# A change to a kernel

A Trainium2 kernel in raw Bass. Each change is traced through the code before it is run; then its result is given, and at the end why.

## The inputs

From the reference program:

~~~python
D_MODEL = 1024
BATCH = 1
SEQ = 256
DEPTH = 1
RET_HEADS = 8
RET_DK = 64
RET_DV = 128
DN_HEADS = 8
DN_DK = 128
DN_DV = 128
CHUNK = 128
SHORT_CONV = 4
FFN_CONV = 3
D_FF = 2816
ROPE_BASE = 10000.0
EPS = 1e-6
GN_EPS = 1e-5
RET_QK = RET_HEADS * RET_DK
RET_V = RET_HEADS * RET_DV
DN_QK = DN_HEADS * DN_DK
DN_V = DN_HEADS * DN_DV
SPLITS = (RET_QK, RET_QK, RET_V, RET_V, DN_QK, DN_QK, DN_V, DN_V, DN_HEADS, DN_HEADS, D_MODEL, D_MODEL)
D_IN = sum(SPLITS)
DN_CONV_CH = 2 * DN_QK + DN_V
DEPTH_2 = 2
N_META = 16
N_MIXERS = 2
EXPAND = 2
D_INNER = EXPAND * D_MODEL
RMS_EPS = 1e-6
N_RWKV_LAYERS = (DEPTH_2 + 1) // 2
N_MLA_LAYERS = DEPTH_2 // 2
RWKV_HEAD = 64
RWKV_HEADS = D_INNER // RWKV_HEAD
DECAY_LORA = 64
AAA_LORA = 64
RWKV_WIDTHS = (D_INNER, D_INNER, D_INNER, D_INNER, DECAY_LORA, AAA_LORA)
N_LERP = len(RWKV_WIDTHS)
RWKV_IN = sum(RWKV_WIDTHS)
GN_EPS_2 = 64e-5
MLA_HEADS = 16
QK_NOPE = 128
QK_ROPE = 64
V_HEAD = 128
Q_LORA = 512
KV_LORA = 256
Q_BLOCK = 128
def setup_inputs(seed=0):
    out = dict(first_inputs(seed))
    for name, value in second_inputs(seed + 1).items():
        if name != "x":
            out[name + "_2"] = value
    return out
def setup_inputs(seed=0):
    import zlib
    import numpy as np
    out = dict(_drawn_inputs(seed))
    spreads = {}
    factors = {'ffn_conv_b': 3.617,
     'rwkv_k_k_2': 3.21,
     'rwkv_ln_w_2': 2.977,
     'mla_q_norm_2': 5.043,
     'mla_kv_norm_2': 3.786,
     'rwkv_ln_b_2': 3.705}
    for name, (base, spread) in spreads.items():
        noise = np.random.default_rng([zlib.crc32(name.encode()), seed]).standard_normal(out[name].shape)
        drawn = base * np.exp(spread * noise) if base else spread * noise
        out[name] = __import__('jax').numpy.asarray(drawn.astype(out[name].dtype))
    for name, factor in factors.items():
        out[name] = (out[name] * factor).astype(out[name].dtype)
    return out
~~~

## The kernel

This version passes the check below. Parts that the changes do not touch are left out, as marked.

~~~python
from contextlib import ExitStack
import numpy as np
import concourse.bass as bass
from concourse import mybir
F32 = mybir.dt.float32
F32R = mybir.dt.float32r
ALU = mybir.AluOpType
ACT = mybir.ActivationFunctionType
AX_X = mybir.AxisListType.X
P = 128
D = 1024
DT = D // P
T1 = 256
# ... lines 14 to 17 left out
DFF = 2816
FT = DFF // P
# ... lines 20 to 27 left out
EPS = 1e-6
GN_EPS = 1e-5
GN_EPS_2 = 64e-5
# ... lines 31 to 35 left out
FFN_END = 2064 + (FT + DT) * T1
# ... lines 37 to 44 left out
MLA_CKV, MLA_ROPE, MLA_G = 512, 768, 832
def weight_order():
    def tile(w, k, m, off=0):
        return (w, k * P, [(off + m * P, P)])
    def outs(w, off, ms, kt):
        return [tile(w, k, m, off) for m in ms for k in range(kt)]
    def wide(w, k, off):
        return [(w, k * P, [(off + j * P, P)]) for j in range(4)]
    order = []
    for off, n in ((O_RQ, 4), (O_RK, 4)):
        order += outs("w_in", off, range(n), DT)
    for g in range(2):
        for k in range(DT):
            order += wide("w_in", k, O_RV + 512 * g)
# ... lines 59 to 65 stand in the diff
    order += outs("w_down", 0, range(8), FT)
    order += [("rwkv_w_in_2", k * P, [(RW_WLO, P)]) for k in range(DT)]
    for p in range(PAIRS):
        for off in (INNER, 0, 2 * INNER, RW_G):
            order += outs("rwkv_w_in_2", off, [p], DT)
    for m, k0, k1 in OUT_PIECES:
        order += [tile("rwkv_w_out_2", k, t) for k in range(k0, k1) for t in m]
    order += outs("mla_w_in_2", MLA_CKV, range(2), DT)
    order += [("mla_w_in_2", k * P, [(MLA_ROPE, 64), (MLA_ROPE, 64)]) for k in range(DT)]
    order += outs("mla_w_in_2", 0, range(4), DT)
    for g in range(4):
        for k in range(2):
            order += [("mla_w_kv_up_2", k * P, [((4 * g + j) * 256 + 128, P)]) for j in range(4)]
    for h in range(AH):
        if h % 2 == 0:
            order += [("mla_w_q_up_2", k * P, [(h * 192 + 128, 64), (h * 192 + 320, 64)]) for k in range(4)]
        order += [("mla_w_q_up_2", k * P, [(h * 192, P)]) for k in range(4)]
        order += [("mla_w_kv_up_2", k * P, [(h * 256, P)]) for k in range(2)]
        order += outs("mla_w_in_2", MLA_G, [h], DT)
    order += outs("mla_w_out_2", 0, range(8), IT)
    return order
# ... lines 87 to 125 left out
    return sum(RET_FILL[x] for x in names[:names.index(slot) + 1])
NBLOCKS = len(weight_order())
NCHUNKS = -(-NBLOCKS // CB)
VECTORS = [("g_mix", 8), ("ret_norm_g", 8), ("dn_conv_w", 96), ("dn_norm_g", 1), ("g_ffn", 8),
           ("ffn_conv_w", 132), ("ffn_conv_b", 44), ("g_final", 8), ("norm_pre_2", 16), ("norm_post_2", 16),
           ("rwkv_mu_2", 48), ("rwkv_w0_2", 16), ("rwkv_a0_2", 16), ("rwkv_k_k_2", 16), ("rwkv_k_a_2", 16),
           ("rwkv_r_k_2", 16), ("rwkv_ln_w_2", 16), ("rwkv_ln_b_2", 16), ("mla_q_norm_2", 4),
           ("mla_kv_norm_2", 2), ("a_log", 1), ("dt_bias", 1)]
VOFF, _at = {}, 0
for _name, _n in VECTORS:
    VOFF[_name] = _at
    _at += _n
NVEC = _at
def constants():
# ... lines 140 to 146 stand in the diff
    out["ones64"] = half * 1.0
    out["mean64"] = half / 64
    out["center64"] = np.eye(P) - half / 64
    out["perm"] = ((i ^ 32) == j) * 1.0
    out["strict"] = (i > j) * 1.0
    out["causal"] = (i >= j) * 1.0
    out["pair"] = -1.0 * ((i == j + 1) & (i % 2 == 1))
    out["pmask"], out["pmask0"] = pair_masks()
    sel = np.zeros((P, H1, P))
    for h in range(H1):
        sel[h, h] = 1
    out["sel"] = sel.reshape(P, -1)
    for name, n in (("mask_rw", P), ("mask_rw0", META)):
        m = np.zeros((P, 4, n))
# ... lines 161 to 166 left out
    out["reset"] = np.broadcast_to(~np.isin(np.arange(T2), starts) * 1.0, (P, T2))
# ... lines 168 to 187 left out
    return np.concatenate(large, axis=1) * 1.0, np.concatenate(small, axis=1) * 1.0
# ... lines 189 to 200 left out
def build(nc, xT, metaT, wstream, vecs, consts, decays, wdbda, wlora, outT):
    ctx = ExitStack()
    with ctx:
# ... lines 204 to 206 left out
        def S(name):
            if name not in sems:
                sems[name] = ctx.enter_context(nc.semaphore(name))
            return sems[name]
# ... lines 211 to 216 left out
        sq = sb("sq", [P, DT, T2])
# ... lines 218 to 220 left out
            arena = over_arena.enter_context(nc.sbuf_tensor("arena", [P, ARENA], F32))
# ... lines 222 to 231 left out
        with ExitStack() as over_arena:
# ... lines 233 to 235 left out
            prod_hi, prod_lo = part("prod_hi", [P, FT, T1]), part("prod_lo", [P, FT, T1])
# ... lines 237 to 256 left out
        dz, gr, gd = area(0, 8, T1), area(2048, 8, T1), area(4096, 8, T1)
        conv = area(6216, 24, T1)
# ... lines 259 to 261 left out
        qk = sq[:, :, 0:T1]
# ... lines 263 to 299 left out
        prod = area(2064, FT, T1)
# ... lines 301 to 320 left out
        sqf = sq[:, :, :].rearrange("p a b -> p (a b)")
# ... lines 322 to 362 left out
        bank = [ctx.enter_context(nc.psum_tensor(f"bank{i}", [P, 512], F32)) for i in range(8)]
# ... lines 364 to 367 left out
        def eps_col(i):
            return con[:, COFF["eps"] + i:COFF["eps"] + i + 1]
# ... lines 370 to 395 left out
        ffn_units = (2 * FT * DT + DT * FT) // UB
# ... lines 397 to 404 left out
        def down_units(b):
            return min(first_units + 2 * FT + 3 + FT * (b + 1) // UB, ffn_end)
# ... lines 407 to 409 left out
        def unit_used(i):
            if end_of_unit[i] is not None:
                return S("proj_done"), end_of_unit[i]
# ... lines 413 to 418 left out
        def split_lo(engine, ops, i, signal):
# ... lines 420 to 422 left out
            ops.tensor_tensor(lo, whole, hi.bitcast(F32), ALU.subtract).then_inc(S(signal), 1)
        @block.sync
        def _(sp):
# ... lines 426 to 429 left out
            for c in range(NCHUNKS):
# ... lines 431 to 434 left out
                elif c >= SLOTS:
                    sp.wait_ge(S("proj_done"), last_reader[c - SLOTS])
                sp.dma_start(ring[:, (c % SLOTS) * CB * P:(c % SLOTS + 1) * CB * P], wstream[c])\
                  .then_inc(loaded[c % SLOTS], 16)
                if c in (16, 384 // CB + SLOTS):
# ... lines 440 to 443 left out
                    else:
                        sp.wait_ge(S("proj_done"), 44)
# ... lines 446 to 454 left out
        def _(pe):
# ... lines 456 to 458 left out
            def weights(width=1):
                b = blk[0]
                c = b // CB
                if c > seen[0]:
                    seen[0] = c
                    pe.wait_ge(loaded[c % SLOTS], 16 * (c // SLOTS + 1))
                at = (b % (CB * SLOTS)) * P
                blk[0] += width
                return ring[:, at:at + width * P]
            def free_bank():
                if pn[0] >= 2:
                    pe.wait_ge(S("proj_taken"), pn[0] - 1)
                b = bank[pn[0] % 2]
                pn[0] += 1
                return b
            def project(rhs, kt, T, signal=None, base=0):
                b = free_bank()
                for k in range(kt):
                    if signal is not None:
                        pe.wait_ge(S(signal), base + k + 1)
                    ins = nc.tensor.matmul(b[:, 0:T], weights(), rhs(k), start=k == 0, stop=k == kt - 1)
                ins.then_inc(S("proj_done"), 1)
            def project_split(x_hi, x_lo, kt, signal=None, base=0, T=T1):
                b = free_bank()
                for k in range(kt):
                    j = (blk[0] - unit_start[0]) % UB
                    i = unit_at[blk[0] - j]
                    if j == 0:
                        pe.wait_ge(S(("w_lo_even", "w_lo_odd")[i % 2]), i // 2 + 1)
                    blk[0] += 1
                    if signal is not None:
                        pe.wait_ge(S(signal), base + k + 1)
                    hi, lo = [x[:, j * P:(j + 1) * P] for x in unit(i)[1:3]]
                    nc.tensor.matmul(b[:, 0:T], hi, x_hi[:, k, :], start=k == 0, stop=False)
                    nc.tensor.matmul(b[:, 0:T], hi, x_lo[:, k, :], start=False, stop=False)
                    ins = nc.tensor.matmul(b[:, 0:T], lo, x_hi[:, k, :], start=False, stop=k == kt - 1)
                    if j == UB - 1 and k != kt - 1:
                        ins.then_inc(S("unit_used"), 1)
                ins.then_inc(S("proj_done"), 1)
            def project_tokens(lhs, kt, spans):
                b0 = blk[0]
                for t, (a, n) in enumerate(spans):
                    blk[0] = b0
                    b = free_bank()
                    for k in range(kt):
                        ins = nc.tensor.matmul(b[0:n, :], lhs(k)[:, a:a + n], weights(4), start=k == 0, stop=k == kt - 1)
                    ins.then_inc(S("proj_done"), 1)
            squares = [0]
            def sum_tile(t, nt, T, slot=0):
                squares[0] += 1
                pe.wait_ge(S("norm_sq"), squares[0])
                ins = nc.tensor.matmul(bank[2][:, 0:T], C("ones"), sq[:, slot + t, 0:T], start=t == 0, stop=t == nt - 1)
                if t == nt - 1:
                    ins.then_inc(S("norm_sum"), 1)
# ... lines 513 to 522 stand in the diff
            norm(DT, T1)
            uT = lambda k: u[:, k, 0:T1]
            for m in range(8):
                project_split(in_hi, in_lo, DT, None if m else "u_lo_ready")
            project_tokens(uT, DT, [(0, P), (P, P)])
            pe.wait_ge(S("con_loaded"), 16)
            for b in range(8):
                ins = nc.tensor.matmul(bank[3 + b // 2][:, (b % 2) * T1:(b % 2 + 1) * T1], C("perm"), qkraw[:, b, :],
                                       start=True, stop=True)
            ins.then_inc(S("swapped"), 1)
            project_tokens(uT, DT, [(0, P), (P, P)])
            for _m in range(24):
                project_split(in_hi, in_lo, DT)
            pe.wait_ge(S("wdb_loaded"), 16)
            for j in range(2):
# ... lines 538 to 541 left out
            for _m in range(8):
                project_split(in_hi, in_lo, DT)
# ... lines 544 to 554 left out
            def ret_fill(slot):
                while ret_filled[0] < ret_fill_end(slot):
                    k = ret_filled[0] % DT
                    if k == 0:
                        ret_current[0] = free_bank()
                    ins = nc.tensor.matmul(ret_current[0][:, 0:T1], weights(), uT(k), start=k == 0, stop=k == DT - 1)
                    if k == DT - 1:
                        ins.then_inc(S("proj_done"), 1)
# ... lines 563 to 601 left out
            def dn_fill(upto):
                while dn_filled[0] < upto:
                    j, k = divmod(dn_filled[0], DT)
                    if k == 0:
                        if j == 8:
                            pe.wait_ge(S("ret_gated"), 1)
                        dn_current[0] = free_bank()
                    x = u[:, k, 0:T1] if j < 8 else ro[:, k, :]
                    ins = nc.tensor.matmul(dn_current[0][:, 0:T1], weights(), x, start=k == 0, stop=k == DT - 1)
                    if k == DT - 1:
                        ins.then_inc(S("proj_done"), 1)
                    dn_filled[0] += 1
            def dn_begin(g):
# ... lines 615 to 620 left out
                for m, hd, t in dn_tiles(g):
                    ins = nc.tensor.matmul(bank[4][:, m * P:(m + 1) * P], conv[:, hd, t], conv[:, hd, t], start=True, stop=True)
# ... lines 623 to 625 left out
            def dn_grams(g):
                for m, hd, t in dn_tiles(g):
                    nc.tensor.matmul(bank[5][:, m * P:(m + 1) * P], conv[:, hd, t], conv[:, 8 + hd, t], start=True, stop=True)
                for m, hd, t in dn_tiles(g):
                    nc.tensor.transpose(bank[6][:, m * P:(m + 1) * P], conv[:, 16 + hd, t], C("ident"))
                for m, hd, t in dn_tiles(g):
                    ins = nc.tensor.transpose(bank[7][:, m * P:(m + 1) * P], conv[:, hd, t], C("ident"))
# ... lines 633 to 636 left out
            for g in range(4):
# ... lines 638 to 684 left out
                for i in range(2):
                    nc.tensor.matmul(bank[4][:, i * P:(i + 1) * P], Ud[:, 2 * i + 1, :], vb[:, 2 * i + 1, :], start=True, stop=False)
                    ins = nc.tensor.matmul(bank[4][:, i * P:(i + 1) * P], w1T[:, i, :], S1[:, i, :], start=False, stop=True)
                ins.then_inc(S("dn_v1"), 1)
                dn_fill(dn_fill_end(g, "v1"))
                pe.wait_ge(S("dn_v1_taken"), g + 1)
                pe.wait_ge(S("dn_e_ready"), g + 1)
                for i in range(2):
                    nc.tensor.matmul(bank[5][:, i * T1:i * T1 + P], vn0[:, i, :], attn[:, 2 * i, :], start=True, stop=True)
                    nc.tensor.matmul(bank[5][:, i * T1 + P:(i + 1) * T1], S1[:, i, :], qd[:, i, :], start=True, stop=False)
                    ins = nc.tensor.matmul(bank[5][:, i * T1 + P:(i + 1) * T1], vn1[:, i, :], attn[:, 2 * i + 1, :],
                                           start=False, stop=True)
                ins.then_inc(S("dn_o"), 1)
                if g < 3:
# ... lines 699 to 715 stand in the diff
            pe.wait_ge(S("lerped"), 1)
            b = free_bank()
            wb = []
            for k in range(DT):
                wb.append(weights())
                for j in range(2):
                    ins = nc.tensor.matmul(b[64 * j:64 * j + 64, 0:T2], wb[k][:, 64 * j:64 * j + 64], xs_wa[:, j, k, :],
                                           start=k == 0, stop=k == DT - 1)
            ins.then_inc(S("proj_done"), 1)
            filled = [0]
            current = [None]
            def fill(upto):
                while filled[0] < upto:
                    q, k = divmod(filled[0], sum(RW_OUTS))
# ... lines 730 to 733 left out
                    if k == 0:
# ... lines 735 to 742 left out
                        current[0] = free_bank()
# ... lines 744 to 748 left out
                    else:
                        x = xs[:, {R_K: 0, R_R: 1, R_V: 2, R_G: 3}[j], k, :]
                        ins = nc.tensor.matmul(b[:, 0:T2], weights(), x, start=k == 0, stop=k == DT - 1)
                    if k == RW_OUTS[j] - 1:
                        ins.then_inc(S("proj_done"), 1)
# ... lines 754 to 756 left out
            def fill_out(n):
                for t, k, ends in out_blocks[outs_filled[0]:outs_filled[0] + n]:
                    if t < 2 and k == 0:
                        pe.wait_ge(S("proj_taken"), pn[0] - 1 + t)
                    if t == 0 and k in (13, 14):
                        pe.wait_ge(S("rw_pair_done"), k + 1)
                    ins = nc.tensor.matmul(out_bank(t)[:, 0:T2], weights(), yo[:, k, :], start=k == 0, stop=k == IT - 1)
                    if ends:
                        ins.then_inc(S("proj_done"), 1)
# ... lines 766 to 836 left out
            pe.wait_ge(S("proj_taken"), pn[0])
# ... lines 838 to 922 left out
            pe.wait_ge(S("proj_taken"), pn[0] + 1)
# ... lines 924 to 935 left out
            for m in range(2 + 1):
                project(u2, DT, T2, None if m else "u_tile", 2 * DT)
            norm(2, T2)
            for _m in range(4):
                project(u2, DT, T2)
# ... lines 941 to 947 left out
            def project_q(hd):
                if hd % 2 == 0:
                    project_split(cqn_hi, cqn_lo, 4, T=T2)
                    raw = pn[0]
                project_split(cqn_hi, cqn_lo, 4, T=T2)
                if hd % 2 == 0:
                    pe.wait_ge(S("proj_taken"), raw)
                    nc.tensor.matmul(bank[2][:, 0:T2], C("perm"), qr[:, (hd // 2) % 2, 0, :], start=True, stop=True)\
                        .then_inc(S("qr_swapped"), 1)
            def project_k(hd):
                project_split(ckvn_hi, ckvn_lo, 2, T=T2)
                in_ready[hd] = pn[0]
            def scores(hd):
# ... lines 961 to 963 left out
                pe.wait_ge(S("proj_taken"), in_ready[hd])
# ... lines 965 to 995 left out
            project_split(u2_hi, u2_lo, DT, T=T2)
            pe.wait_ge(S("kr_ready"), 1)
            for hd in range(AH):
# ... lines 999 to 1005 left out
                if hd + 1 < AH:
                    project_k(hd + 1)
                    project_split(u2_hi, u2_lo, DT, T=T2)
# ... lines 1009 to 1011 left out
            project_and_sum(lambda k: om[:, k, :], IT, T2)
            assert blk[0] == NBLOCKS
        @block.scalar
        def _(act):
            taken_n = [0]
            parts_done = [0]
            chain = [0]
            def link(ins):
                chain[0] += 1
                ins.then_inc(S("act_chain"), 1)
                act.wait_ge(S("act_chain"), chain[0])
            def take(out, func=ACT.Copy, rows_=slice(0, P), n=T1, **kw):
                i = taken_n[0]
                taken_n[0] += 1
                act.wait_ge(S("proj_done"), i + 1 + parts_done[0])
                nc.scalar.activation(out, bank[i % 2][rows_, 0:n], func, **kw).then_inc(S("proj_taken"), 1)
            norm_n = [0]
            def norm_square(src, slot, T):
                nc.scalar.activation(sq[:, slot, 0:T], src, ACT.Square).then_inc(S("norm_sq"), 1)
            def norm_root(T, width):
                norm_n[0] += 1
                act.wait_ge(S("norm_sum"), norm_n[0])
                nc.scalar.activation(sd[:, 0:T], bank[2][:, 0:T], ACT.Sqrt, bias=eps_col(0), scale=1.0 / width)\
                    .then_inc(S("norm_sd"), 1)
            def norm_of_h(base, T):
                for t in range(DT):
                    if base is not None:
                        act.wait_ge(S("h_tile"), base + t + 1)
                    norm_square(h[:, t, T2 - T:], t, T)
                norm_root(T, D)
            split = [0]
            def split_hi(upto):
                while split[0] < min(upto, len(unit_start)):
                    i = split[0]
                    split[0] += 1
                    whole, hi, _, c = unit(i)
                    act.wait_ge(loaded[c % SLOTS], 16 * (c // SLOTS + 1))
# ... lines 1049 to 1055 stand in the diff
                            split_hi(down_units(b))
                        take(outs[:, b, :])
                    if b >= 1:
                        act.wait_ge(S("h_tile"), base + b)
                        norm_square(h[:, b - 1, META:], b - 1, T1)
                norm_root(T1, D)
            def take_and_square(out, slot, b=None):
                i = taken_n[0]
                taken_n[0] += 1
                if b is None:
                    b = bank[i % 2]
                act.wait_ge(S("proj_done"), i + 1 + parts_done[0])
                norm_square(b[:, 0:T2], slot, T2)
                nc.scalar.activation(out, b[:, 0:T2], ACT.Copy).then_inc(S("proj_taken"), 1)
            act.dma_start(h[:, :, 0:META], metaT).then_inc(S("x_loaded"), 16)
# ... lines 1071 to 1080 left out
            for b in range(8):
                split_hi(b + HALVES)
                take(qkraw[:, b, :])
            for g in range(2):
                for t in range(2):
                    take(vtok[:, t, g * 512:(g + 1) * 512], n=512)
                if g == 0:
                    split_hi(8 + HALVES)
            def take_conv(b):
                i = taken_n[0]
                taken_n[0] += 1
                act.wait_ge(S("proj_done"), i + 1)
                nc.scalar.activation(raw[:, b, 3:], bank[i % 2][:, 0:T1], ACT.Copy)
                w = V("dn_conv_w", 72 + CONV_FROM[b // 8] + b % 8)
                nc.scalar.activation(conv[:, b, :], bank[i % 2][:, 0:T1], ACT.Copy, scale=w).then_inc(S("proj_taken"), 1)
            def conv_silu(s):
                act.wait_ge(S("conv_done"), s + 1)
                nc.scalar.activation(conv[:, 8 * s:8 * s + 8, :], conv[:, 8 * s:8 * s + 8, :], ACT.Silu)\
# ... lines 1099 to 1103 left out
            for b in range(8):
                split_hi(min(32 + b + HALVES, first_units))
                take(rgate[:, b, :])
# ... lines 1107 to 1119 left out
            def ret_take(slot):
                while (ret_took[0] + 1) * DT <= ret_fill_end(slot):
                    b = ret_took[0]
                    take((dz, gr)[b // 8][:, b % 8, :])
                    ret_took[0] += 1
            for hd in range(H1):
# ... lines 1126 to 1128 left out
                if hd == 2:
                    act.wait_ge(S("proj_taken"), 44)
# ... lines 1131 to 1136 left out
            for g in range(4):
# ... lines 1138 to 1143 left out
                nc.scalar.activation((rn2, rn2b)[g % 2], bank[2 + 4 * (g % 2)][:, :], ACT.Sqrt, bias=eps_col(1)).then_inc(S("ret_sd"), 1)
# ... lines 1145 to 1148 left out
            for n in range(8):
                if n == 0:
                    nc.scalar.activation(sq2, conv[:, 0:2, :].rearrange("p a b -> p (a b)"), ACT.Square).then_inc(S("l2_sq"), 1)
# ... lines 1152 to 1157 left out
                nc.scalar.activation((rn2, rn2b)[n % 2], bank[3][:, :], ACT.Sqrt, bias=eps_col(0)).then_inc(S("l2_sd"), 1)
                if n < 7:
                    nc.scalar.activation(sq2, conv[:, 2 * n + 2:2 * n + 4, :].rearrange("p a b -> p (a b)"), ACT.Square)\
                        .then_inc(S("l2_sq"), 1)
                else:
                    act.wait_ge(S("proj_taken"), taken_n[0])
# ... lines 1164 to 1166 left out
            def dn_take(upto):
                while (dn_took[0] + 1) * DT <= upto:
                    b = dn_took[0]
                    take((gd, u)[b // 8][:, b % 8, 0:T1])
                    dn_took[0] += 1
            def dn_root(g):
                act.wait_ge(S("dn_var"), g + 1)
                nc.scalar.activation(rn2, bank[6][:, :], ACT.Sqrt, bias=eps_col(0)).then_inc(S("dn_sd"), 1)
# ... lines 1175 to 1213 left out
                        dn_tokens(g)
                    dn_take(dn_fill_end(g, f"delta{l}"))
                act.wait_ge(S("dn_wv"), g + 1)
                nc.scalar.activation(w1T, bank[2][:, 0:256], ACT.Copy)
                nc.scalar.activation(vn0, bank[2][:, 256:512], ACT.Copy).then_inc(S("dn_wv_taken"), 1)
                dn_take(dn_fill_end(g, "wv"))
                act.wait_ge(S("dn_s"), g + 1)
                nc.scalar.activation(S1, bank[3][:, 0:256], ACT.Copy).then_inc(S("dn_s_taken"), 1)
                dn_take(dn_fill_end(g, "s"))
                act.wait_ge(S("dn_v1"), g + 1)
                nc.scalar.activation(vn1, bank[4][:, 0:256], ACT.Copy).then_inc(S("dn_v1_taken"), 1)
                dn_take(dn_fill_end(g, "v1"))
                act.wait_ge(S("dn_o"), g + 1)
                nc.scalar.activation(sq2, bank[5][:, :], ACT.Square).then_inc(S("dn_o_sq"), 1)
# ... lines 1228 to 1235 stand in the diff
                act.wait_ge(S("u_tile"), DT + t + 1)
                nc.scalar.activation(u_hi[:, t, :], u[:, t, 0:T1], ACT.Copy).then_inc(S("u_hi_ready"), 1)
            act.wait_ge(S("up_zeroed"), 1)
            def up_silu(m):
                act.wait_ge(S("upc_ready"), m + 1)
                nc.scalar.activation(prod[:, m, :], upc[:, 2 * (m % 2), :], ACT.Silu).then_inc(S("up_silu"), 1)
            for m in range(FT):
                s = 2 * (m % 2)
                if m >= 2:
                    act.wait_ge(S("upc_ready"), m - 1)
                split_hi(first_units + 2 * m + 3)
                take(up[:, s, 2:])
                split_hi(first_units + 2 * m + 4)
                take(up[:, s + 1, 2:])
                if m >= 1:
                    up_silu(m - 1)
            up_silu(FT - 1)
# ... lines 1253 to 1255 left out
            act.wait_ge(S("proj_done"), taken_n[0] + 1 + parts_done[0])
            i = taken_n[0]
            taken_n[0] += 1
            act.wait_ge(S("lo_zeroed"), 2)
            nc.scalar.activation(lo[0:64, 0, :], bank[i % 2][0:64, 0:T2], ACT.Tanh)
            nc.scalar.activation(lo[64:128, 1, :], bank[i % 2][64:128, 0:T2], ACT.Copy).then_inc(S("proj_taken"), 1)
            took = [0]
            def take_rwkv(q, j):
# ... lines 1264 to 1268 left out
                if j == R_K:
                    take(gin[:, q % 2, 2, :], n=T2)
                    act.wait_ge(S("proj_taken"), taken_n[0])
                    nc.scalar.activation(kk2, gin[:, q % 2, 2, :], ACT.Square, scale=V("rwkv_k_k_2", q)).then_inc(S("rw_kk2"), 1)
                elif j in (R_W, R_A):
                    i = j - R_W
                    take(gin[:, q % 2, i, :], ACT.Tanh, n=T2, bias=half_bias[:, i * PAIRS + q:i * PAIRS + q + 1], scale=0.5)
                elif j == R_KK:
                    if q >= 1:
                        act.wait_ge(S("rw_feats"), q)
                    take(sdk, ACT.Sqrt, n=T2)
                elif j in (R_R, R_V):
                    take(gin[:, q % 2, 3 if j == R_R else 4, :], n=T2)
                elif j == R_BONUS:
                    if q >= 3:
                        act.wait_ge(S("rw_pair_done"), q - 2)
                    take(bonv[:, q % 3, :], n=T2)
                else:
                    i = taken_n[0]
                    taken_n[0] += 1
                    act.wait_ge(S("proj_done"), i + 1 + parts_done[0])
# ... lines 1290 to 1292 left out
                    nc.scalar.activation(gtanh, bank[i % 2][:, 0:T2], ACT.Tanh, scale=0.5).then_inc(S("proj_taken"), 1)
# ... lines 1294 to 1323 left out
            def deviation(p):
# ... lines 1325 to 1327 left out
                nc.scalar.activation(sdn, bank[6][:, 0:T2], ACT.Sqrt, bias=eps_col(2)).then_inc(S("rw_sd"), 1)
# ... lines 1329 to 1412 left out
            take(kr[:, 0, :], n=T2)
# ... lines 1414 to 1416 left out
            for g in range(4):
                for t, n in ((0, P), (1, P), (2, META)):
                    take(vt[0:n, t, g * 512:(g + 1) * 512], rows_=slice(0, n), n=512)
# ... lines 1420 to 1433 left out
            def split_ahead():
                split_hi(head_units(int(starts[taken_n[0] + 1 + parts_done[0]])))
            def take_q(hd):
                if hd % 2 == 0:
                    split_ahead()
                    take(qr[:, (hd // 2) % 2, 0, :], n=T2)
                split_ahead()
                take(hin[:, hd % 2, 0, :], n=T2)
            def take_k_gate(hd):
                split_ahead()
                take(hin[:, hd % 2, 1, :], n=T2)
# ... lines 1445 to 1447 left out
                i = taken_n[0]
                taken_n[0] += 1
                act.wait_ge(S("proj_done"), i + 1 + parts_done[0])
# ... lines 1451 to 1453 left out
                nc.scalar.activation(atanh, bank[i % 2][:, 0:T2], ACT.Tanh, scale=0.5).then_inc(S("proj_taken"), 1)
# ... lines 1455 to 1458 left out
                nc.scalar.activation(pT[0:META, pb, 416:432], bank[6][0:META, 416:432], ACT.Copy).then_inc(S("at_pT_taken"), 1)
            take_q(0)
            take_k_gate(0)
            for hd in range(AH):
                pb = hd % 2
                if hd >= 1:
                    take_pT(hd - 1)
                if hd + 1 < AH:
                    take_q(hd + 1)
                act.wait_ge(S("at_max"), hd + 1)
                nc.scalar.activation(pr[:, pb, 0:128], pr[:, pb, 0:128], ACT.Exp, scale=SCALE_A, bias=nm[:, pb, 3:4], accum_out=nm[:, pb, 6:7])
                nc.scalar.activation(pr[:, pb, 128:384], pr[:, pb, 128:384], ACT.Exp, scale=SCALE_A, bias=nm[:, pb, 4:5], accum_out=nm[:, pb, 7:8])
                nc.scalar.activation(pr2[0:META, pb, :], pr2[0:META, pb, :], ACT.Exp, scale=SCALE_A, bias=nm[0:META, pb, 5:6],
                                     accum_out=nm[0:META, pb, 8:9]).then_inc(S("at_exp"), 1)
# ... lines 1473 to 1478 stand in the diff
        @block.vector
        def _(dve):
            chain = [0]
            V_ = nc.vector
            def link(ins):
                chain[0] += 1
                ins.then_inc(S("dve_chain"), 1)
                dve.wait_ge(S("dve_chain"), chain[0])
            norm_n = [0]
            def norm(outs, srcs, gains, T, signal, **kw):
                norm_n[0] += 1
                dve.wait_ge(S("norm_sd"), norm_n[0])
                link(V_.reciprocal(rs[:, 0:T], sd[:, 0:T]))
                for o, s, g in zip(outs, srcs, gains):
                    ins = V_.scalar_tensor_tensor(out=o, in0=s, scalar=g, in1=rs[:, 0:T], op0=ALU.mult, op1=ALU.mult)
                    if signal is not None:
                        ins.then_inc(S(signal), 1)
                if signal is None:
# ... lines 1497 to 1520 left out
            V_.tensor_tensor(qk, qk, qkraw, ALU.add).then_inc(S("qk_ready"), 1)
# ... lines 1522 to 1526 left out
            def rows_decay():
                dve.wait_ge(S("row_ln"), 1)
                dve.wait_ge(S("row_abs"), 1)
                link(V_.tensor_tensor(rows[0:8, 1, :], rows[0:8, 1, :], rows[0:8, 5, :], ALU.add))
                link(V_.tensor_scalar(rows[0:8, 1, :], rows[0:8, 1, :], sd[0:8, 0:1], -1.0, ALU.mult, ALU.mult))
                link(V_.memset(rows[0:8, 5, :], 1.0))
                for c in range(2):
                    t = slice(c * CH, (c + 1) * CH)
                    ins = V_.tensor_tensor_scan(rows[0:8, 2, t], rows[0:8, 5, t], rows[0:8, 1, t], 0.0, ALU.mult, ALU.add)
# ... lines 1536 to 1538 left out
            for s, first in enumerate(CONV_FROM):
                ahead = 8 + 8 * (s + 1) + 2
                split_even(ahead)
                dve.wait_ge(S("proj_taken"), 12 + 8 * (s + 1))
                for n, tap in enumerate((0, 1, 2)):
                    split_even(min(ahead + 2 * n + 2, first_units))
                    for b in range(8):
                        w = V("dn_conv_w", tap * 24 + first + b)
                        src, dst = raw[:, 8 * s + b, tap:tap + T1], conv[:, 8 * s + b, :]
                        ins = V_.scalar_tensor_tensor(out=dst, in0=src, scalar=w, in1=dst, op0=ALU.mult, op1=ALU.add)
# ... lines 1549 to 1578 left out
            for s, sc in ((0, 1.0), (1, float(DN_SCALE))):
                for g in range(4):
# ... lines 1581 to 1584 left out
                    cc = conv[:, 8 * s + 2 * g:8 * s + 2 * g + 2, :]
# ... lines 1586 to 1594 left out
            def dn_scale(g, i):
                dve.wait_ge(S("dn_inv"), 4 * g + 4)
                V_.scalar_tensor_tensor(out=conv[:, 16 + 2 * g + i, :], in0=bank[5][:, i * T1:(i + 1) * T1], scalar=V("dn_norm_g", 0),
                                        in1=rn2[:, i * T1:(i + 1) * T1], op0=ALU.mult, op1=ALU.mult).then_inc(S("dn_out"), 1)
            def dn_gate(g):
# ... lines 1600 to 1602 left out
                z = conv[:, 16 + 2 * g:18 + 2 * g, :]
                V_.tensor_tensor(z, z, dz[:, 2 * g:2 * g + 2, :], ALU.mult).then_inc(S("dn_gated"), 1)
            for g in range(4):
# ... lines 1606 to 1621 left out
                V_.tensor_tensor(first_halves(Upd[1]), by_bit1(Ea), by_bit1(over(C("ident"), 4)), ALU.add).then_inc(S("dn_step"), 1)
                for l in range(1, LEVELS):
# ... lines 1624 to 1635 left out
                    elif l == 6:
                        dve.wait_ge(S("dn_exp"), 2 * g + 2)
                        V_.tensor_tensor(qd, conv[:, 8 + 2 * g:10 + 2 * g, CH:], eg, ALU.mult).then_inc(S("dn_e_ready"), 1)
# ... lines 1639 to 1641 left out
                        ins = V_.tensor_tensor(Ud[:, :, 64:], odd, delta, ALU.subtract)
                    else:
                        ins = V_.tensor_tensor(after(Upd[(l + 1) % 2], l, 1), halves(odd, l), halves(delta, l), ALU.subtract)
                    ins.then_inc(S("dn_step"), 1)
                    if g >= 1 and l <= 2:
                        dn_inverse(g - 1, 2 * l - 1)
                    elif g >= 1 and l == 3:
                        dn_scale(g - 1, 1)
                    elif l == 4:
                        link(V_.tensor_tensor(Em, Em, over(C("causal"), 4), ALU.mult))
            for quarter in range(4):
                dn_inverse(3, quarter)
            for i in range(2):
                dn_scale(3, i)
# ... lines 1656 to 1664 stand in the diff
                        split_even(down_units(b))
                    dve.wait_ge(S("proj_taken"), first + b + 1)
                    V_.tensor_tensor(h[:, b, META:], h[:, b, META:], outs[:, b, :], ALU.add).then_inc(S("h_tile"), 1)
                dve.wait_ge(S("h_tile"), base + DT)
            split_even(first_units + HALVES)
            add_to_h(conv, 68 + 16, 0)
            norm([u[:, t, 0:T1] for t in range(DT)], [h[:, t, META:] for t in range(DT)],
                 [V("g_ffn", t) for t in range(DT)], T1, "u_tile")
            for t in range(DT):
                dve.wait_ge(S("u_tile"), DT + t + 1)
                dve.wait_ge(S("u_hi_ready"), DT + t + 1)
                V_.tensor_tensor(u_lo[:, t, :], u[:, t, 0:T1], u_hi[:, t, :].bitcast(F32), ALU.subtract).then_inc(S("u_lo_ready"), 1)
            V_.memset(up[:, :, 0:2], 0.0).then_inc(S("up_zeroed"), 1)
            for m in range(FT + 1):
                if m < FT:
                    s = 2 * (m % 2)
                    split_even(first_units + 2 * m + 3)
                    dve.wait_ge(S("proj_taken"), 92 + 2 * m + 2)
# ... lines 1683 to 1685 left out
                    for tap in (2, 0, 1):
                        for j in range(2):
                            w = V("ffn_conv_w", tap * 44 + j * FT + m)
                            src, dst = up[:, s + j, tap:tap + T1], upc[:, s + j, :]
                            if tap == 2:
                                ins = V_.tensor_scalar(dst, src, w, V("ffn_conv_b", j * FT + m), ALU.mult, ALU.add)
                            else:
                                ins = V_.scalar_tensor_tensor(out=dst, in0=src, scalar=w, in1=dst, op0=ALU.mult, op1=ALU.add)
# ... lines 1694 to 1701 left out
            n0 = 92 + 2 * FT
# ... lines 1703 to 1713 left out
            for row, dst in ((4, xs_wa[:, 0]), (5, xs_wa[:, 1]), (1, xs[:, 0]), (0, xs[:, 1])):
                for t in range(DT):
                    ins = V_.scalar_tensor_tensor(out=dst[:, t, :], in0=dx[:, t, :], scalar=V("rwkv_mu_2", row * 8 + t),
                                                  in1=u[:, t, :], op0=ALU.mult, op1=ALU.add)
# ... lines 1718 to 1727 left out
            def finish(p):
                dve.wait_ge(S("rw_normed"), p + 1)
                link(V_.scalar_tensor_tensor(out=sdn, in0=sdn, scalar=V("rwkv_ln_b_2", p), in1=bonv[:, p % 3, :], op0=ALU.add, op1=ALU.add))
                V_.scalar_tensor_tensor(out=yo[:, p, :], in0=sdn, scalar=0.5, in1=gate[:, p % 3, :], op0=ALU.mult, op1=ALU.mult).then_inc(S("rw_pair_done"), 1)
            def chain_state(p, c):
                dve.wait_ge(S("rw_state"), 2 * p + c + 1)
                if c == 1:
                    link(V_.tensor_tensor(S0, S0, bank[5][:, 0:P], ALU.add))
# ... lines 1736 to 1739 left out
            def feats_sums(q):
                sg = gin[:, q % 2, 0, :]
                dve.wait_ge(S("proj_taken"), p0 + 8 * q + R_A + 1)
                link(V_.tensor_scalar(gin[:, q % 2, 0:2, :], gin[:, q % 2, 0:2, :], 0.5, 0.5, ALU.mult, ALU.add))
                link(V_.tensor_tensor_scan(cs, C("reset", T2), sg, 0.0, ALU.mult, ALU.add))
# ... lines 1745 to 1748 left out
            def feats_decay(q):
                sg = gin[:, q % 2, 0, :]
                V_.tensor_tensor(fcol[:, q % 3], cs[:, META - 1:META + CH:CH], mids, ALU.add)
# ... lines 1752 to 1754 left out
            def feats_key(q):
                dve.wait_ge(S("proj_taken"), p0 + 8 * q + R_K + 1)
                link(V_.scalar_tensor_tensor(out=kp, in0=kp, scalar=1.0, in1=gin[:, q % 2, 2, :], op0=ALU.add, op1=ALU.mult))
# ... lines 1758 to 1762 left out
            def feats_bonus(q):
                dve.wait_ge(S("proj_taken"), p0 + 8 * q + R_R + 1)
                V_.scalar_tensor_tensor(out=tk, in0=gin[:, q % 2, 3, :], scalar=V("rwkv_r_k_2", q), in1=kp, op0=ALU.mult, op1=ALU.mult)
            def feats_norm(q, half):
                t = slice(half * T2 // 2, (half + 1) * T2 // 2)
                if half == 0:
                    dve.wait_ge(S("proj_taken"), p0 + 8 * q + R_KK + 1)
# ... lines 1770 to 1787 left out
            for p in range(PAIRS):
# ... lines 1789 to 1791 left out
                for i, c in enumerate((1, 2, 0)):
# ... lines 1793 to 1803 left out
                    if c == 2:
                        dve.wait_ge(S("rw_grams_taken"), 3 * p + 2)
                        V_.tensor_tensor(first_halves(Up[1]), by_bit1(GG[:, p % 2, :, 0:P]), by_bit1(over(C("ident"), 4)), ALU.add)
                dve.wait_ge(S("rw_grams_taken"), 3 * p + 3)
                V_.tensor_tensor(first_halves(U0p[1][0:META]), by_bit1(G0[0:META, p % 2, :, 0:META]),
                                 by_bit1(over(C("ident", META, META), 2)), ALU.add)\
# ... lines 1810 to 1812 left out
                dve.wait_ge(S("proj_taken"), p0 + 8 * p + R_BONUS + 1)
                V_.tensor_tensor(bonv[:, p % 3, :], bonv[:, p % 3, :], gin[:, p % 2, 4, :], ALU.mult).then_inc(S("rw_bonus_taken"), 1)
                for l in range(1, LEVELS):
# ... lines 1816 to 1821 left out
                    if l == 1:
                        dve.wait_ge(S("proj_taken"), p0 + 8 * p + R_G + 1)
                        V_.scalar_tensor_tensor(out=gate[:, p % 3, :], in0=gtanh, scalar=1.0, in1=gate[:, p % 3, :],
                                                op0=ALU.add, op1=ALU.mult).then_inc(S("rw_gated"), 1)
# ... lines 1826 to 1869 left out
            def post(layer):
# ... lines 1871 to 1874 left out
                for t in range(DT):
                    if t == 0:
                        dve.wait_ge(S("proj_taken"), (n1, n_all)[layer])
                    link(V_.scalar_tensor_tensor(out=mixed[:, t, :], in0=mixed[:, t, :], scalar=V("norm_post_2", 8 * layer + t),
                                                 in1=rs[:, :], op0=ALU.mult, op1=ALU.mult))
                    V_.tensor_tensor(h[:, t, :], h[:, t, :], mixed[:, t, :], ALU.add).then_inc(S("h_tile"), 1)
# ... lines 1881 to 1892 left out
            V_.tensor_tensor(kr[:, 1, :], kr[:, 1, :], kr[:, 0, :], ALU.add).then_inc(S("kr_ready"), 1)
# ... lines 1894 to 1905 left out
            def rotate_q(hd):
# ... lines 1907 to 1910 left out
                V_.tensor_tensor(q[:, 2, :], q[:, 1, :], q[:, 0, :], ALU.add).then_inc(S("qr_ready"), 1)
            def gated(hd):
                g = hin[:, hd % 2, 2, :]
                dve.wait_ge(S("proj_taken"), gate_taken[hd])
                V_.scalar_tensor_tensor(out=g, in0=atanh, scalar=1.0, in1=g, op0=ALU.add, op1=ALU.mult).then_inc(S("at_gated"), 1)
# ... lines 1916 to 1924 left out
            for hd in range(AH):
# ... lines 1926 to 1930 left out
                V_.tensor_tensor(pr[:, pb, :], bank[3][:, 0:384], C("amask", 384), ALU.add)
                V_.tensor_tensor(pr2[0:META, pb, :], bank[4][0:META, 0:T2], C("amask2", T2, META), ALU.add).then_inc(S("at_masked"), 1)
# ... lines 1933 to 1952 left out
        def _(pool):
            for i in range(1, first_units, 2):
                split_lo(pool, nc.gpsimd, i, "w_lo_odd")
            for m in range(-1, FT + 1):
                if m < FT:
                    split_lo(pool, nc.gpsimd, first_units + 2 * m + 3, "w_lo_odd")
                if m >= 1:
                    pool.wait_ge(S("ffn_prod"), m)
                    nc.gpsimd.tensor_copy(prod_hi[:, m - 1, :], prod[:, m - 1, :]).then_inc(S("prod_hi_ready"), 1)
                    pool.wait_ge(S("prod_hi_ready"), m)
                    nc.gpsimd.tensor_tensor(prod_lo[:, m - 1, :], prod[:, m - 1, :], prod_hi[:, m - 1, :].bitcast(F32), ALU.subtract)\
                        .then_inc(S("prod_split"), 1)
            for i in range(first_units + 2 * FT + 3, ffn_end, 2):
# ... lines 1966 to 1971 left out
            for row, dst in ((2, xs[:, 2]), (3, xs[:, 3])):
                for t in range(DT):
                    ins = nc.gpsimd.tensor_scalar(dst[:, t, :], dx[:, t, :], V("rwkv_mu_2", row * 8 + t), None, ALU.mult)
                ins.then_inc(S("scaled_pool"), 1)
                pool.wait_ge(S("scaled_pool"), row - 1)
                nc.gpsimd.tensor_tensor(dst, dst, u[:, :, :], ALU.add).then_inc(S("lerped_pool"), 1)
            pool.wait_ge(S("lerped_pool"), 2)
            pool.wait_ge(S("lerped"), 3)
            nc.gpsimd.memset(U0w, 0.0).then_inc(S("rw_zeroed"), 1)
            pool.wait_ge(S("rw_zeroed"), 1)
            nc.gpsimd.memset(A20p, 0.0).then_inc(S("rw_zeroed"), 1)
            pool.wait_ge(S("rw_zeroed"), 2)
            nc.gpsimd.memset(T0, 0.0).then_inc(S("rw_zeroed"), 1)
            pool.wait_ge(S("rw_zeroed"), 3)
            for i in range(ffn_end + 1, len(unit_start), 2):
# ... lines 1987 to 1993 stand in the diff
    n += [len(m) * (k1 - k0) for m, k0, k1 in OUT_PIECES] + [DT] * 7 + [0, 0, 8] * 4
    for hd in range(AH):
        n += ([4] if hd % 2 == 0 else []) + [4, 2, DT]
    return n + [IT] * 8
def kernel(**inputs):
    import concourse.bacc as _bacc
    from concourse.bass_utils import run_bass_kernel_spmd as _run
    a = {k: np.asarray(v) for k, v in inputs.items()}
    two = {k: (v[0] if v.ndim == 3 else v) for k, v in a.items()}
    stream = np.zeros((NCHUNKS, P, CB, P), np.float32)
    for b, (w, r0, pieces) in enumerate(weight_order()):
        at = 0
        for c0, n in pieces:
            stream[b // CB, :, b % CB, at:at + n] = two[w][r0:r0 + P, c0:c0 + n]
            at += n
    vecs = np.zeros((P, NVEC), np.float32)
    for name, n in VECTORS:
# ... lines 2011 to 2014 left out
        else:
            vecs[:, VOFF[name]:VOFF[name] + n] = a[name].reshape(n, P).T
# ... lines 2017 to 2035 left out
~~~

## The check

Each version is built for the chip and then run in the instruction-level simulator with its race detector on. The run must end, and the outputs must be finite and agree with the reference within bounds. A version can fail by a data race, a semaphore race, a deadlock, NaN or inf, wrong values, a read of memory that it has not written, or a refusal by the build. The simulator fills memory that was never written with NaN and refuses most reads of bytes that still belong to an earlier tile.

## Change 1, to the kernel above

~~~diff
--- before.py
+++ after.py
@@ -59,7 +59,8 @@
     for off in (O_DK, O_DQ, O_DV, O_RG, O_DZ, O_GR, O_GD):
         order += outs("w_in", off, range(8), DT)
     order += outs("w_ret_br", 0, range(8), DT)
-    order += outs("w_dn_br", 0, range(8), DT)
+    order += [tile("w_dn_br", k, m) for ks in (range(6), range(6, DT)) for m in range(2) for k in ks]
+    order += outs("w_dn_br", 0, range(2, 8), DT)
     order += outs("w_o", 0, range(8), DT)
     for m in range(FT):
         order += outs("w_up", 0, [m], DT) + outs("w_up", DFF, [m], DT)
@@ -140,7 +141,7 @@
     f = np.float32
     i, j = np.arange(P)[None, :], np.arange(P)[:, None]
     out = {"ident": np.eye(P), "ones": np.ones((P, P))}
-    out["eps"] = np.broadcast_to(np.array([EPS, GN_EPS, GN_EPS_2]), (P, 3))
+    out["eps"] = np.broadcast_to(np.array([EPS, GN_EPS, GN_EPS_2, 0.0]), (P, 4))
     out["mean128"] = np.full((P, P), 1 / 128)
     out["center128"] = np.eye(P) - 1 / 128
     half = (i // 64) == (j // 64)
@@ -513,10 +514,10 @@
             def norm(nt, T, slot=0):
                 for t in range(nt):
                     sum_tile(t, nt, T, slot)
-            def project_and_sum(rhs, kt, T):
+            def project_and_sum(rhs, kt, T, signal=None):
                 for m in range(DT + 2):
                     if m < DT:
-                        project(rhs, kt, T)
+                        project(rhs, kt, T, None if m else signal)
                     if m >= 2:
                         sum_tile(m - 2, DT, T)
             pe.wait_ge(S("con_first"), 16)
@@ -699,17 +700,24 @@
                     dn_begin(g + 1)
                 pe.wait_ge(S("dn_o_sq"), g + 1)
                 nc.tensor.matmul(bank[6][:, :], C("mean128"), sq2, start=True, stop=True).then_inc(S("dn_var"), 1)
-            pe.wait_ge(S("dn_gated"), 4)
-            for _m in range(8):
+            pe.wait_ge(S("dn_gated"), 3)
+            first_two = [free_bank(), free_bank()]
+            for ks in (range(6), range(6, DT)):
+                if ks[0] == 6:
+                    pe.wait_ge(S("dn_gated"), 4)
+                for m in range(2):
+                    for k in ks:
+                        ins = nc.tensor.matmul(first_two[m][:, 0:T1], weights(), conv[:, 16 + k, :], start=k == 0, stop=k == DT - 1)
+                    if ks[0] == 6:
+                        ins.then_inc(S("proj_done"), 1)
+            for _m in range(6):
                 project(lambda k: conv[:, 16 + k, :], DT, T1)
-            pe.wait_ge(S("merged"), 1)
-            project_and_sum(lambda k: gr[:, k, :], DT, T1)
+            project_and_sum(lambda k: gr[:, k, :], DT, T1, "merged")
             for m in range(2 * FT):
                 project_split(u_hi, u_lo, DT, None if m else "u_lo_ready", DT)
-            pe.wait_ge(S("prod_split"), FT)
             for m in range(DT + 2):
                 if m < DT:
-                    project_split(prod_hi, prod_lo, FT)
+                    project_split(prod_hi, prod_lo, FT, None if m else "prod_split")
                 if m >= 2:
                     sum_tile(m - 2, DT, T1)
             norm(DT, T2)
@@ -1049,7 +1057,10 @@
                     if i >= HALVES:
                         act.wait_ge(*unit_used(i - HALVES))
                     nc.scalar.activation(hi, whole, ACT.Copy).then_inc(S("w_hi_ready"), 1)
+            def root_table():
+                nc.scalar.activation(eps_col(3), eps_col(0), ACT.Sqrt)
             def take_for_sum(outs, base):
+                root_table()
                 for b in range(DT + 1):
                     if b < DT:
                         if base:
@@ -1228,8 +1239,7 @@
             dn_root(3)
             nc.scalar.activation(gr, gr, ACT.Sigmoid)
             nc.scalar.activation(gd, gd, ACT.Sigmoid).then_inc(S("gates_ready"), 1)
-            for b in range(8):
-                take(sq[:, b, 0:T1])
+            taken_n[0] += 8
             split_hi(first_units + HALVES)
             take_for_sum(conv, 0)
             for t in range(DT):
@@ -1473,6 +1483,7 @@
                 if hd + 1 < AH:
                     take_k_gate(hd + 1)
             take_pT(AH - 1)
+            root_table()
             for b in range(DT):
                 take_and_square(mo2[:, b, :], b)
             norm_root(T2, D)
@@ -1656,9 +1667,12 @@
             dn_gate(3)
             dve.wait_ge(S("gates_ready"), 1)
             V_.tensor_tensor(gr, gr, u[:, :, 0:T1], ALU.mult)
-            dve.wait_ge(S("proj_taken"), 68 + 16)
-            link(V_.tensor_tensor(gd, gd, sq[:, :, 0:T1], ALU.mult))
-            V_.tensor_tensor(gr, gr, gd, ALU.add).then_inc(S("merged"), 1)
+            dve.wait_ge(S("proj_taken"), 68 + 8)
+            for b in range(8):
+                dve.wait_ge(S("proj_done"), 68 + 8 + b + 1)
+                V_.tensor_tensor(gd[:, b, :], gd[:, b, :], bank[b % 2][:, 0:T1], ALU.mult).then_inc(S("proj_taken"), 1)
+                dve.wait_ge(S("proj_taken"), 68 + 8 + b + 1)
+                V_.tensor_tensor(gr[:, b, :], gr[:, b, :], gd[:, b, :], ALU.add).then_inc(S("merged"), 1)
             def add_to_h(outs, first, base):
                 for b in range(DT):
                     if base:
@@ -1987,7 +2001,7 @@
                 split_lo(pool, nc.gpsimd, i, "w_lo_odd")
 DN_SCALE = 128 ** -0.5
 def gemm_sizes():
-    n = [DT] * 8 + [0, 4 * DT] * 2 + [DT] * 56 + [DT] * 24 + [DT] * (2 * FT) + [FT] * 8
+    n = [DT] * 8 + [0, 4 * DT] * 2 + [DT] * 56 + [DT] * 8 + [14, 2] + [DT] * 14 + [DT] * (2 * FT) + [FT] * 8
     n += [DT]
     for p in range(PAIRS):
         n += [0, 0, DT, DT, 0, DT, 0, DT]
~~~

### Trace

1. Inventory in diff order.
- `weight_order`: the first two output tiles of `w_dn_br` become k 0-5 for m 0, 1, then k 6-7 for m 0, 1. The other six tiles follow.
- `constants`: `eps` goes from 3 columns to 4.
- `project_and_sum`: takes a `signal`, used at m = 0 only.
- PE: waits `dn_gated` 3, takes two banks, waits `dn_gated` 4, then six whole projections. The waits on `merged` and `prod_split` become per-k waits.
- ACT: `root_table` writes `eps_col(3)`, in `take_for_sum` and after the last `take_pT`.
- ACT: eight takes into `sq` give way to `taken_n[0] += 8`.
- DVE: reads banks 0 and 1 itself, increments `proj_taken` eight times and `merged` eight times.
- `gemm_sizes`: `[DT] * 24` becomes `[DT] * 8 + [14, 2] + [DT] * 14`.

2. Does the stream order match the reads? Stream: m0 k0..5, m1 k0..5, m0 k6,7, m1 k6,7. The PE nest is `for ks`, `for m`, `for k in ks`, with one `weights()` each, so the order is the same. It uses 16 blocks, and 48 follow for m = 2..7. `k * P` rows against `conv[:, 16 + k, :]` agree.

3. Do the sizes fit? The first `proj_done` comes after m0 k7, at block 6+6+2 = 14; the second after 2 more. The entries number 8+2+14 = 24, and the blocks 64+16+112 = 192 = 24·8. Gemm indices after this group are therefore unchanged. A chunk holding m1's early blocks is released by the increment on m1 k7, which follows them in PE order, and the Trainium skill (TensorE) says that matmuls complete in program order. Could the ring stall on the 14-block gemm? `project_tokens` already rereads 32 blocks under one group, so the ring holds more than 14.

4. Gemm numbering: 8 + 4 + 56 = 68 before `w_ret_br`, 76 before `w_dn_br`, 84 before `w_o`, 92 before `w_up`. At `first_two`, pn = 76 waits `proj_taken` >= 75 and gives bank 0; pn = 77 waits >= 76 and gives bank 1. The DVE uses `bank[b % 2]`, b = 0 giving bank 0 and b = 1 giving bank 1. The next projection, pn = 78, waits >= 77, the increment on the DVE's read of bank 0. At the last, pn = 83 waits >= 82, the read at b = 5 of bank 1. Banks and counts match.

5. Two accumulation groups are open at once. Can one `start` clear the other's bits? The Trainium skill (PSUM) limits the clearing to the bank and the quadrants written. These groups lie in separate banks, and nothing else on PE writes bank 0 or 1 between the halves. Both partial sums survive.

6. `dn_gated` 3: each `dn_gate(g)` writes conv 16+2g and 17+2g and increments once. Three increments cover 16..21, which is k 0..5. k 6, 7 are read after 4. The DVE's gate 3 writes only 22 and 23, disjoint from the early reads. Gate 3 needs `dn_var` of g = 3, whose matmul PE issues before this wait, so there is no cycle.

7. `proj_taken` now has two incrementing engines. Could increments mix? The DVE waits `proj_taken` >= 76, all of ACT's earlier takes, before its first increment. At b = 0 it reaches 77 and waits for 77; at b = 3, 80; at b = 7, 84. ACT's next increment is the take with i = 84, which waits `proj_done` >= 85. That is PE's `w_o` m = 0, whose k = 7 waits `merged` >= 8. The eighth `merged` follows the DVE's own wait for 84. Every increment is on an ordered path.

8. DVE data hazards. `gd[:, b, :]` is written with a `proj_taken` increment, and the add that reads it waits for that number. Is the preceding unlinked `gr * u` also complete? It was issued earlier on the same engine's FIFO, and the completion of the later gd product, waited on by number, follows it. `gates_ready` covers the sigmoids and, behind the earlier ACT takes, `u`. The product has one PSUM and one SBUF input, which is legal for VectorE.

9. Does the DVE read meet PE or ACT in a bank? At b = 0 it reads bank 0 while PE writes m1 k6,7 into bank 1. At b = 1 it reads bank 1 while PE may write gemm 78 into bank 0, freed by 77. ACT's last read of bank 1 was gemm 75, covered by the wait for 76. ACT's read of bank 0 for gemm 84 comes after `merged` 8, when the DVE's reads have ended.

10. `merged` per k: `project(..., signal)` with base 0 waits 1..8, tile k with increment k+1. The signal is absent for m >= 1, by when all eight have arrived. PE reads gr tile 0 while the DVE writes tile 1, disjoint bytes. No printed line waits on `merged` otherwise.

11. ACT after the removed takes. It now reaches `split_hi(first_units + HALVES)` earlier. Could this hang the takes? The DVE has taken over gemms 76..83, and its merge block waits only on `gates_ready`, already issued, `proj_taken` and `proj_done`. PE can advance through `w_dn_br` without ACT. The slot reuse inside `split_hi` still waits on `unit_used`. The storage formula for units is left out.

12. `sq` is no longer written there. Who orders ACT's later `norm_square` into sq against older readers? It waits `h_tile` 1, which needs gemm 84, and that needs all of `w_dn_br` and the merge, later than the old first overwrite at gemm 76. The only printed reader of the old take results, the gd product, was replaced. `sum_tile` reads sq only after `norm_sq`.

13. `root_table`: input `eps_col(0)` is 1e-6, already used by ACT in norm roots. Output is column 3, which exists now through the fourth entry; no printed reader uses it. Other engines read other columns. Its repeated writes stand apart by whole projections that ACT waits for. The value is finite, 1e-3. Offsets of later constants shift by 4 bytes, still aligned for fp32. The code that forms COFF and the con width is left out.

14. `prod_split` per k: the pool increments after `prod_lo` of tile m-1, itself after waiting for `prod_hi_ready` m. PE at k = 0 needs 1, at k = 10 needs 11, at k = 21 needs 22. The bank: pn = 136 waits `proj_taken` >= 135, so bank 0's last content is taken. PE starts sooner, yet no producer waits for PE to hold back. `proj_done` 137 still implies all 22 tiles, so the outputs ACT writes afterwards keep their old order. The unit waits come in the same order as before.

15. The last `project_and_sum` call has no signal and evaluates to None for every m, as before.

16. Weighing: nothing printed fails. The riskiest new access is the DVE's read of banks 0 and 1 with its increments on `proj_taken`. It is closed by the wait for 68 + 8 in front and, behind, by `merged` 8 gating gemm 84 before ACT's next increment. Remaining doubt lies in left-out lines: con's layout and unit storage. The forecast is that the version passes.

Verdict before the run: it passes the check (chance of passing: 86 in 100).

### Result

The version read memory that it had not written, or went out of bounds.

~~~text
RuntimeError: Attempt to read data for sbuf tensor arena (id: 14) accessed memory that's potentially conflicting with
  - w_hi2 (line 224, 
~~~

## Trying a fix

The message, cut after "line 224", says a read through arena touched bytes that now belong to w_hi2, a tensor likely laid over arena for later weight halves. The eight removed takes made ACT wait for proj_done 77 to 84 before split_hi(first_units + HALVES). With `taken_n[0] += 8` alone, ACT goes from dn_root(3) and the sigmoids straight to split_hi. PE may still read conv[:, 16 + k, :], part of arena, in the w_dn_br projections. The unit_used waits guard only earlier weight halves. A repair must restore ACT's order after the last w_dn_br gemm. One wait before split_hi does so and covers the pool behind w_hi_ready; split_even already follows the merge.

~~~diff
--- before.py
+++ after.py
@@ -1241,4 +1241,5 @@
             nc.scalar.activation(gd, gd, ACT.Sigmoid).then_inc(S("gates_ready"), 1)
             taken_n[0] += 8
+            act.wait_ge(S("proj_done"), taken_n[0] + parts_done[0])
             split_hi(first_units + HALVES)
             take_for_sum(conv, 0)
~~~

At that line taken_n[0] is 84, so ACT writes the new halves only after PE has finished w_dn_br, which itself follows dn_gated 4. This is the old bound. No cycle arises: gemms 76 to 83 need DVE's proj_taken increments and streamed weights, not ACT. Later proj_done increments follow the counted ones on PE. The merge's gr and gd reads ran beside split_hi before as well. A second fault in constants or prod_split remains possible, but less likely than a pass. Chance of passing: 88 in 100.

The patched version passed the check.

The run confirms that ordering ACT's split after `proj_done` 84 is enough in the simulator; the patched version was not run on a chip. It cures the fault and gives up only ACT's early start on `split_hi`, keeping DVE's direct bank reads. That `conv` lies in `arena`, that `split_hi` writes `w_hi2` at this point, and that the pool waits on `w_hi_ready`, rest on left-out lines. "not ACT" is too broad: gemm 76 waits for `proj_taken` 75, which includes ACT's earlier takes.

## Why change 1 failed

The deciding rule comes from the message and the code: bytes that two tensors share may be rewritten only after the last reader of the older one. Before the change the `proj_done` wait in the last `take(sq[:, b, 0:T1])` protected the shared bytes, although the take was written only to fetch a result. The run does not say which arena reader was overtaken. The merge's reads of `gd` and `gr` are unlikely, since in the passing version nothing printed held `split_hi` back behind them. The Trainium skill's architecture page says that engines synchronise only through semaphores, so a chip could read weights there too (not run).

The trace in hindsight. Step 11 went wrong. It saw that ACT "now reaches `split_hi(first_units + HALVES)` earlier" but asked only whether that could hang, and let `unit_used` stand as the guard for the slot's reuse. That guard orders an earlier weight unit and says nothing of arena tiles under the one being written. Step 12 asked who had relied on the removed takes, but only for `sq`. The printed code gave the warning: `arena` is allocated through `over_arena`, a name that a second stack takes up again with `prod_hi` and `prod_lo`, and the eight waits on `proj_done` stood just before the split. The matching DVE call, `split_even(first_units + HALVES)`, still stands after the whole merge; the patched version puts ACT's call behind the last `w_dn_br` gemm again. Step 16 therefore named the wrong access as riskiest. The counts of steps 3, 4 and 7 hold against the printed lines.

To carry over. When takes are moved off an engine and only their count is kept, list the semaphore waits that go with them, and check each later write of that engine into aliased memory against the last readers of the tiles beneath, not only against the previous user of the same slot.
